# Dummy matmuls into PSUM bank 2 that keep TensorE active through the routing phase, before the expert matmuls

A Trainium2 kernel in raw Bass, reviewed for correctness before it was run.

## The reference

~~~python
import math
import jax, jax.numpy as jnp
from jax import lax
import numpy as np
D_MODEL = 1024
BATCH = 1
SEQ = 128
DEPTH = 1
DEC_BATCH = 1
DEC_SEQ = 512
PAST_LEN = 256
GRID_W = 64
RET_HEADS = 4
RET_KD = D_MODEL // 8
RET_VD = D_MODEL // 4
RET_CHUNK = 128
DIFF_HEADS = 8
DIFF_HD = D_MODEL // 16
Q_BLOCK = 128
ROPE_BASE = 10000.0
N_GROUPS = 4
EXPERTS_PER_GROUP = 8
N_EXPERTS = N_GROUPS * EXPERTS_PER_GROUP
EXPERT_TOP_K = 2
EXPERT_FF = D_MODEL // 4
NORM_EPS = 1e-6
RET_QK_W = RET_HEADS * RET_KD
RET_V_W = RET_HEADS * RET_VD
DIFF_QK_W = DIFF_HEADS * 2 * DIFF_HD
DIFF_V_W = DIFF_HEADS * 2 * DIFF_HD
IN_WIDTHS = (RET_QK_W, RET_QK_W, RET_V_W, RET_V_W, DIFF_QK_W, DIFF_QK_W, DIFF_V_W, D_MODEL, D_MODEL)
IN_SPLITS = tuple(sum(IN_WIDTHS[:i + 1]) for i in range(len(IN_WIDTHS) - 1))
IN_W = sum(IN_WIDTHS)
kernel_name = 'hybrid_retention_diffattn_hmoe_diffusion_step'
F32 = jnp.float32
def rmsnorm(x, g):
    xf = x.astype(F32)
    y = xf * lax.rsqrt(jnp.mean(xf * xf, axis=-1, keepdims=True) + NORM_EPS)
    return (y * g.astype(F32)).astype(x.dtype)
def head_groupnorm(o, g):
    B, T = o.shape[0], o.shape[1]
    mu = jnp.mean(o, axis=-1, keepdims=True)
    d = o - mu
    y = d * lax.rsqrt(jnp.mean(d * d, axis=-1, keepdims=True) + NORM_EPS)
    return y.reshape(B, T, -1) * g.astype(F32)
def axial_rope(x):
    T, dh = x.shape[1], x.shape[-1]
    n_rows = T // GRID_W
    row = jnp.repeat(jnp.arange(n_rows), GRID_W).astype(F32)
    col = jnp.tile(jnp.arange(GRID_W), n_rows).astype(F32)
    axis_dim = dh // 2
    n_freq = axis_dim // 2
    inv = ROPE_BASE ** (-jnp.arange(n_freq, dtype=F32) / n_freq)
    def rot(part, pos):
        ang = pos[:, None] * inv[None, :]
        cos = jnp.cos(ang)[None, :, None, None, :]
        sin = jnp.sin(ang)[None, :, None, None, :]
        p1, p2 = part[..., :n_freq], part[..., n_freq:]
        return jnp.concatenate([p1 * cos - p2 * sin, p1 * sin + p2 * cos], axis=-1)
    xf = x.astype(F32)
    out = jnp.concatenate([rot(xf[..., :axis_dim], row), rot(xf[..., axis_dim:], col)], axis=-1)
    return out.astype(x.dtype)
def retention_chunkwise(q, k, v, log_gamma, s0):
    B, T, H, _ = q.shape
    dv = v.shape[-1]
    n = T // RET_CHUNK
    lg = log_gamma.astype(F32)
    pos = jnp.arange(RET_CHUNK, dtype=F32)
    rel = pos[:, None] - pos[None, :]
    intra = jnp.where(rel >= 0, jnp.exp(lg[:, None, None] * jnp.maximum(rel, 0.0)), 0.0)
    q_dec = jnp.exp(lg[:, None] * (pos + 1.0))[None]
    k_dec = jnp.exp(lg[:, None] * (RET_CHUNK - 1.0 - pos))[None]
    c_dec = jnp.exp(lg * RET_CHUNK)[None, :, None, None]
    def to_chunks(a):
        return a.astype(F32).reshape(B, n, RET_CHUNK, H, a.shape[-1]).swapaxes(0, 1)
    def step(s, qkv):
        qc, kc, vc = qkv
        scores = jnp.einsum('bihd,bjhd->bhij', qc, kc) * intra
        o = (jnp.einsum('bhij,bjhe->bihe', scores, vc)
             + jnp.einsum('bihd,bhi,bhde->bihe', qc, jnp.broadcast_to(q_dec, (B, H, RET_CHUNK)), s))
        s = c_dec * s + jnp.einsum('bjhd,bhj,bjhe->bhde', kc, jnp.broadcast_to(k_dec, (B, H, RET_CHUNK)), vc)
        return s, o
    s_final, o = lax.scan(step, s0.astype(F32), (to_chunks(q), to_chunks(k), to_chunks(v)))
    return o.swapaxes(0, 1).reshape(B, T, H, dv), s_final
def diff_attention(q, k, v, lam):
    B, Tq, H, _, dh = q.shape
    nb = Tq // Q_BLOCK
    qb = q.reshape(B, nb, Q_BLOCK, H, 2, dh).swapaxes(0, 1)
    vf = v.astype(F32)
    scale = dh ** -0.5
    def block(qblk):
        s = jnp.einsum('bqhcd,bkhcd->bchqk', qblk, k).astype(F32) * scale
        p = jax.nn.softmax(s, axis=-1)
        a = p[:, 0] - lam * p[:, 1]
        return jnp.einsum('bhqk,bkhe->bqhe', a, vf)
    o = lax.map(block, qb)
    return o.swapaxes(0, 1).reshape(B, Tq, H, v.shape[-1])
def mixer(h, ctx, lam, lam_init, w_in, lg_f, lg_b, ret_norm_g, subln_g, w_ret_o, w_diff_o, w_o):
    B, T, _ = h.shape
    rq, rk, rv, rg, dq, dk, dv, gr, gd = jnp.split(h @ w_in, IN_SPLITS, axis=-1)
    rq = rq.reshape(B, T, RET_HEADS, RET_KD)
    rk = rk.reshape(B, T, RET_HEADS, RET_KD) * (RET_KD ** -0.5)
    rv = rv.reshape(B, T, RET_HEADS, RET_VD)
    dq = dq.reshape(B, T, DIFF_HEADS, 2, DIFF_HD)
    dk = dk.reshape(B, T, DIFF_HEADS, 2, DIFF_HD)
    dv = dv.reshape(B, T, DIFF_HEADS, 2 * DIFF_HD)
    if ctx is None:
        s0_f = jnp.zeros((B, RET_HEADS, RET_KD, RET_VD), F32)
        s0_b = s0_f
        q_att, k_att, v_att = dq, dk, dv
    else:
        ctx_k, ctx_v, s0_f, s0_b = ctx
        q_att = axial_rope(dq)
        k_att = jnp.concatenate([axial_rope(dk), ctx_k.astype(dk.dtype)], axis=1)
        v_att = jnp.concatenate([dv, ctx_v.astype(dv.dtype)], axis=1)
    o_f, s_f = retention_chunkwise(rq, rk, rv, lg_f, s0_f)
    o_b, s_b = retention_chunkwise(rq[:, ::-1], rk[:, ::-1], rv[:, ::-1], lg_b, s0_b)
    o_r = head_groupnorm(o_f + o_b[:, ::-1], ret_norm_g)
    ret_out = (jax.nn.silu(rg.astype(F32)) * o_r).astype(h.dtype) @ w_ret_o
    o_d = diff_attention(q_att, k_att, v_att, lam)
    o_d = (o_d * lax.rsqrt(jnp.mean(o_d * o_d, axis=-1, keepdims=True) + NORM_EPS)
           * subln_g.astype(F32) * (1.0 - lam_init))
    diff_out = o_d.reshape(B, T, DIFF_V_W).astype(h.dtype) @ w_diff_o
    merged = jax.nn.sigmoid(gr) * ret_out + jax.nn.sigmoid(gd) * diff_out
    return merged @ w_o, dk, dv, s_f, s_b
def hier_moe(h, rgw, rgb, rew, reb, wg, wu, wd):
    B, T, D = h.shape
    hf = h.reshape(B * T, D)
    p_grp = jax.nn.softmax((hf @ rgw + rgb).astype(F32), axis=-1)
    p_top, g_idx = lax.top_k(p_grp, 1)
    e_logits = (hf @ rew + reb).astype(F32).reshape(-1, N_GROUPS, EXPERTS_PER_GROUP)
    e_logits = jnp.take_along_axis(e_logits, g_idx[:, :, None], axis=1)[:, 0]
    e_top, e_idx = lax.top_k(jax.nn.softmax(e_logits, axis=-1), EXPERT_TOP_K)
    w = p_top * e_top / jnp.sum(e_top, axis=-1, keepdims=True)
    gidx = g_idx * EXPERTS_PER_GROUP + e_idx
    combine = jnp.einsum('nk,nke->ne', w, jax.nn.one_hot(gidx, N_EXPERTS, dtype=F32))
    a = jax.nn.silu(jnp.einsum('nd,edf->nef', hf, wg)) * jnp.einsum('nd,edf->nef', hf, wu)
    y = jnp.einsum('nef,efd->nd', a * combine[:, :, None].astype(a.dtype), wd)
    return y.reshape(B, T, D)
def trunk_layer(x, mod, ctx, lam, lam_init, n1, n2, w_in, lg_f, lg_b, ret_norm_g, subln_g,
                w_ret_o, w_diff_o, w_o, rgw, rgb, rew, reb, wg, wu, wd):
    sh1, sc1, g1, sh2, sc2, g2 = jnp.split(mod, 6, axis=-1)
    h = rmsnorm(x, n1) * (1.0 + sc1) + sh1
    mix, k_c, v_c, s_f, s_b = mixer(h, ctx, lam, lam_init, w_in, lg_f, lg_b, ret_norm_g, subln_g,
                                    w_ret_o, w_diff_o, w_o)
    x = x + g1 * mix
    h2 = rmsnorm(x, n2) * (1.0 + sc2) + sh2
    x = x + g2 * hier_moe(h2, rgw, rgb, rew, reb, wg, wu, wd)
    return x, k_c, v_c, s_f, s_b
def setup_inputs(seed: int = 0) -> dict:
    key = jax.random.key(seed)
    ks = jax.random.split(key, 32)
    def nrm(k, shape, s):
        return jax.random.normal(k, shape, F32) * s
    base_logit = jnp.log(2.0 ** (5.0 + jnp.arange(RET_HEADS, dtype=F32)) - 1.0)
    return {
        'x_prompt': nrm(ks[0], (BATCH, SEQ, D_MODEL), 1.0),
        'x_sample': nrm(ks[1], (DEC_BATCH, DEC_SEQ, D_MODEL), 1.0),
        'cache_diff_k': nrm(ks[2], (DEC_BATCH, DEPTH, PAST_LEN, DIFF_HEADS, 2, DIFF_HD), 1.0),
        'cache_diff_v': nrm(ks[3], (DEC_BATCH, DEPTH, PAST_LEN, DIFF_HEADS, 2 * DIFF_HD), 1.0),
        'state_ret_fwd': nrm(ks[4], (DEC_BATCH, DEPTH, RET_HEADS, RET_KD, RET_VD), 0.5),
        'state_ret_bwd': nrm(ks[5], (DEC_BATCH, DEPTH, RET_HEADS, RET_KD, RET_VD), 0.5),
        'c': nrm(ks[6], (DEC_BATCH, D_MODEL), 1.0),
        'c_ctx': nrm(ks[7], (D_MODEL,), 1.0),
        'w_ada': nrm(ks[8], (DEPTH, D_MODEL, 6 * D_MODEL), 0.5 * D_MODEL ** -0.5),
        'b_ada': nrm(ks[9], (DEPTH, 6 * D_MODEL), 0.01),
        'norm1_g': 1.0 + nrm(ks[10], (DEPTH, D_MODEL), 0.01),
        'norm2_g': 1.0 + nrm(ks[11], (DEPTH, D_MODEL), 0.01),
        'w_in': nrm(ks[12], (DEPTH, D_MODEL, IN_W), D_MODEL ** -0.5),
        'ret_decay_fwd': base_logit[None] + nrm(ks[13], (DEPTH, RET_HEADS), 0.1),
        'ret_decay_bwd': base_logit[None] + nrm(ks[14], (DEPTH, RET_HEADS), 0.1),
        'ret_norm_g': 1.0 + nrm(ks[15], (DEPTH, RET_V_W), 0.01),
        'diff_lambda_q1': nrm(ks[16], (DEPTH, DIFF_HD), 0.1),
        'diff_lambda_k1': nrm(ks[17], (DEPTH, DIFF_HD), 0.1),
        'diff_lambda_q2': nrm(ks[18], (DEPTH, DIFF_HD), 0.1),
        'diff_lambda_k2': nrm(ks[19], (DEPTH, DIFF_HD), 0.1),
        'diff_subln_g': 1.0 + nrm(ks[20], (DEPTH, 2 * DIFF_HD), 0.01),
        'w_ret_o': nrm(ks[21], (DEPTH, RET_V_W, D_MODEL), RET_V_W ** -0.5),
        'w_diff_o': nrm(ks[22], (DEPTH, DIFF_V_W, D_MODEL), DIFF_V_W ** -0.5),
        'w_o': nrm(ks[23], (DEPTH, D_MODEL, D_MODEL), D_MODEL ** -0.5),
        'router_group_w': nrm(ks[24], (DEPTH, D_MODEL, N_GROUPS), D_MODEL ** -0.5),
        'router_group_b': nrm(ks[25], (DEPTH, N_GROUPS), 0.01),
        'router_expert_w': nrm(ks[26], (DEPTH, D_MODEL, N_EXPERTS), D_MODEL ** -0.5),
        'router_expert_b': nrm(ks[27], (DEPTH, N_EXPERTS), 0.01),
        'moe_w_gate': nrm(ks[28], (DEPTH, N_EXPERTS, D_MODEL, EXPERT_FF), D_MODEL ** -0.5),
        'moe_w_up': nrm(ks[29], (DEPTH, N_EXPERTS, D_MODEL, EXPERT_FF), D_MODEL ** -0.5),
        'moe_w_down': nrm(ks[30], (DEPTH, N_EXPERTS, EXPERT_FF, D_MODEL), EXPERT_FF ** -0.5),
        'final_norm_g': 1.0 + nrm(ks[31], (D_MODEL,), 0.01),
    }
def reference(x_prompt, x_sample, cache_diff_k, cache_diff_v, state_ret_fwd, state_ret_bwd, c, c_ctx,
              w_ada, b_ada, norm1_g, norm2_g, w_in, ret_decay_fwd, ret_decay_bwd, ret_norm_g,
              diff_lambda_q1, diff_lambda_k1, diff_lambda_q2, diff_lambda_k2, diff_subln_g,
              w_ret_o, w_diff_o, w_o, router_group_w, router_group_b, router_expert_w, router_expert_b,
              moe_w_gate, moe_w_up, moe_w_down, final_norm_g):
    xp, xs = x_prompt, x_sample
    silu_ctx = jax.nn.silu(c_ctx)
    silu_c = jax.nn.silu(c)
    ks_l, vs_l, sf_l, sb_l = [], [], [], []
    for l in range(DEPTH):
        lam_init = 0.8 - 0.6 * math.exp(-0.3 * l)
        lam = (jnp.exp(jnp.sum(diff_lambda_q1[l].astype(F32) * diff_lambda_k1[l].astype(F32)))
               - jnp.exp(jnp.sum(diff_lambda_q2[l].astype(F32) * diff_lambda_k2[l].astype(F32))) + lam_init)
        lg_f = jax.nn.log_sigmoid(ret_decay_fwd[l].astype(F32))
        lg_b = jax.nn.log_sigmoid(ret_decay_bwd[l].astype(F32))
        shared = (lam, lam_init, norm1_g[l], norm2_g[l], w_in[l], lg_f, lg_b, ret_norm_g[l], diff_subln_g[l],
                  w_ret_o[l], w_diff_o[l], w_o[l], router_group_w[l], router_group_b[l],
                  router_expert_w[l], router_expert_b[l], moe_w_gate[l], moe_w_up[l], moe_w_down[l])
        mod_p = silu_ctx @ w_ada[l] + b_ada[l]
        mod_s = (silu_c @ w_ada[l] + b_ada[l])[:, None, :]
        xp, k_c, v_c, s_f, s_b = trunk_layer(xp, mod_p, None, *shared)
        ks_l.append(k_c)
        vs_l.append(v_c)
        sf_l.append(s_f.astype(xp.dtype))
        sb_l.append(s_b.astype(xp.dtype))
        ctx = (cache_diff_k[:, l], cache_diff_v[:, l], state_ret_fwd[:, l], state_ret_bwd[:, l])
        xs, _, _, _, _ = trunk_layer(xs, mod_s, ctx, *shared)
    y_prompt = rmsnorm(xp, final_norm_g)
    y_sample = rmsnorm(xs, final_norm_g)
    new_diff_k = jnp.stack(ks_l, axis=1)
    new_diff_v = jnp.stack(vs_l, axis=1)
    new_ret_fwd = jnp.stack(sf_l, axis=1)
    new_ret_bwd = jnp.stack(sb_l, axis=1)
    return (y_prompt, y_sample, new_diff_k, new_diff_v, new_ret_fwd, new_ret_bwd)
_drawn_inputs = setup_inputs
def setup_inputs(seed=0):
    import zlib
    import numpy as np
    out = dict(_drawn_inputs(seed))
    spreads = {}
    factors = {'state_ret_fwd': 3.983,
     'state_ret_bwd': 4.076,
     'norm1_g': 4.864,
     'norm2_g': 6.699,
     'ret_norm_g': 8.0,
     'diff_lambda_q1': 3.787,
     'diff_lambda_q2': 4.562,
     'diff_lambda_k2': 3.753,
     'diff_subln_g': 8.0,
     'router_group_b': 8.0,
     'router_expert_b': 8.0,
     'final_norm_g': 5.79}
    for name, (base, spread) in spreads.items():
        noise = np.random.default_rng([zlib.crc32(name.encode()), seed]).standard_normal(out[name].shape)
        drawn = base * np.exp(spread * noise) if base else spread * noise
        out[name] = __import__('jax').numpy.asarray(drawn.astype(out[name].dtype))
    for name, factor in factors.items():
        out[name] = (out[name] * factor).astype(out[name].dtype)
    return out
~~~

## The kernel before

This version passed the check below.

Parts that the change does not touch are left out, as marked.

~~~python
from contextlib import ExitStack
import numpy as np
import concourse.bass as bass
from concourse import mybir
F32 = mybir.dt.float32
F32R = mybir.dt.float32r
BF16 = mybir.dt.bfloat16
I32 = mybir.dt.int32
U32 = mybir.dt.uint32
ALU = mybir.AluOpType
ACT = mybir.ActivationFunctionType
AXX = mybir.AxisListType.X
P = 128
D = 1024
KC = D // P
HK = KC // 2
NT = 5
PT = NT - 1
N512 = 512
N256 = 256
RH, RK, RV = 4, 128, 256
AH, DH = 8, 64
CTX = 256
KEYS = 512 + CTX
GRP, EPG, NE, FF = 4, 8, 32, 256
BLK = 64
PAIRS = NE // 2
OVER = 20
SLOTS = (NE + OVER) * BLK
NPAIR = (NE + OVER) // 2
NOWHERE = 4096
EPS = 1e-6
BIG = 1e30
def host_constants():
# ... lines 35 to 37 left out
    parts = {}
    parts["ident"] = np.eye(P, dtype=np.float32)
    parts["rel_f"] = np.maximum(rel, 0)
    parts["rel_b"] = np.maximum(-rel, 0)
# ... lines 42 to 52 left out
    parts["sin"] = np.sin(ang)
    parts = {k: parts[k] for k in ("rel_f", "rel_b", "on_f", "on_b", "pos_f", "pos_b", "ident", "kpos", "sel", "cos", "sin")}
    main = np.concatenate([np.asarray(v, np.float32) for v in parts.values()], 1)
    at, off = 0, {}
# ... lines 57 to 67 left out
    tile, choice = np.tile(np.arange(NT), 2)[None, :], np.repeat(np.arange(2), NT)[None, :]
# ... lines 69 to 79 left out
def build(nc, a, o, coff, roff, nconst, nroute):
    ctx = ExitStack()
    with ctx:
        sem_names = {}
        def sem(name):
            s = ctx.enter_context(nc.semaphore(name))
            sem_names[name] = s
            return s
        def sb(name, shape, dt=F32):
            return ctx.enter_context(nc.sbuf_tensor(name, shape, dt))
        KB = 256
# ... lines 91 to 97 left out
        def tiles(kb, t, n):
            return at(kb, t * n).rearrange("p (t n) -> p t n", t=t)
        setup_n = coff["ident"][0]
        const, const0 = sb("const", [P, nconst - setup_n]), at(20, setup_n)
        def C(k):
# ... lines 103 to 147 left out
        decay_e = at(65, 8 * P).rearrange("p (h n) -> p h n", h=8)
        x1 = tiles(0, NT, D)
        g1_rows = tiles(20, 2, D)
        merge_t = at(76, N512)
# ... lines 152 to 160 left out
        R = lambda k: route[:, roff[k][0]:roff[k][1]]
# ... lines 162 to 246 left out
        ps = ctx.enter_context(nc.psum_tensor("ps", [P, 8, N512], F32))
        B = lambda i: ps[:, i, :]
# ... lines 249 to 252 left out
        h2_dram = nc.dram_tensor("h2_rows", [NT * P, D], F32).ap()
        gates_dram = nc.dram_tensor("gates", [2, P, NT, D], F32).ap()
        y_dram = nc.dram_tensor("y_rows", [2 * NT * P, D], F32).ap()
        mod_dram = nc.dram_tensor("mod_rows_dram", [2, 6 * D], F32).ap()
# ... lines 257 to 259 left out
        SECTIONS = ["rq", "rk", "rv0", "rv1", "dq0", "dk0", "dv0", "rg0", "rg1", "gr0", "gr1", "gd0", "gd1", "dq1", "dk1", "dv1",
                    "wr0", "wr1", "wd0", "wd1", "wo0", "wo1"]
        UNITS = [(s, kh) for s in SECTIONS for kh in range(2)]
        unit_at = {u: i for i, u in enumerate(UNITS)}
        LEFT = lambda s: {"wr": "o", "wd": "od", "wo": "m"}.get(s[:2], "h")
# ... lines 265 to 271 left out
        FIRST_BANK = (0, 1, 3, 4, 5)
        STAY = {s: FIRST_BANK for s in ("rk", "rv0", "rv1")}
        STAY.update({s: (2, 3, 4, 5, 6) for s in ("rg0", "rg1", "dq1", "dk1", "dv1", "wd0", "wd1", "wo0")})
        STAY["wo1"] = (0, 1, 2, 0, 1)
        plan = []
        dense = []
# ... lines 278 to 333 left out
        UPDATES = [("b", 3), ("b", 2), ("b", 1), ("f", PT), ("b", PT), ("f", 0), ("f", 1), ("f", 2)]
# ... lines 335 to 417 left out
        for item in with_left("m", "wo0"):
            emit(item)
            if item == ("mm", "wo0", 1, 1):
                plan.append(("B",))
        last = [("mm", "wo1", 0, 0), ("cv", len(UNITS) - 1), ("mm", "wo1", 1, 0), ("R", 0, 0), ("mm", "wo1", 2, 0), ("L", 0, 0),
                ("mm", "wo1", 0, 1), ("mm", "wo1", 1, 1), ("R", 0, 1), ("R", 1, 0), ("mm", "wo1", 3, 0),
                ("L", 0, 1), ("L", 1, 0), ("Q", 0),
                ("mm", "wo1", 2, 1), ("R", 1, 1), ("R", 2, 0), ("N", 0), ("mm", "wo1", 4, 0), ("L", 1, 1), ("L", 2, 0), ("Q", 1),
                ("mm", "wo1", 3, 1), ("R", 2, 1), ("R", 3, 0), ("N", 1), ("mm", "wo1", 4, 1), ("L", 2, 1), ("Q", 2), ("Q", 3),
                ("R", 3, 1), ("N", 2), ("L", 3, 0), ("Q", 4), ("R", 4, 0), ("R", 4, 1), ("L", 3, 1), ("N", 3), ("L", 4, 0), ("L", 4, 1), ("N", 4)]
        for item in last:
            if item[0] == "mm":
                put_dense(*item)
            else:
                plan.append(item)
        where = {(item[:3] if item[0] == "mm" else item): n for n, item in enumerate(dense)}
        index = {item: n for n, item in enumerate(dense)}
        def final_engine(n):
# ... lines 436 to 477 left out
        for e in plan:
            if e[0] == "gate":
                spill_at[e[1:]] = len(spill_at)
        last_of = {s: where[("mm", s, PT)] for s in SECTIONS[1:]}
        unit_end = {n: unit_at[(item[1], item[3])] for n, item in enumerate(dense) if item[0] == "mm" and item[2] == PT}
        end_of = {i: n for n, i in unit_end.items()}
# ... lines 484 to 497 left out
        RET = [PT, 0, 1, 2, 3]
# ... lines 499 to 558 left out
        def _(sp):
# ... lines 560 to 630 left out
            def keys_out(half):
                c0 = N512 * half
                wait_freed(sp, where[("mm", f"dk{half}", PT)])
                sp.dma_start(o["out_k"][0, 0].rearrange("t h c d -> t (h c d)")[:, c0:c0 + N512], dk[:, PT, :]).then_inc(st_kv[half], 16)
            def values_out(half):
                c0 = N512 * half
                wait_freed(sp, where[("mm", f"dv{half}", PT)])
                sp.dma_start(o["out_v"][0, 0].rearrange("t h d -> t (h d)")[:, c0:c0 + N512], dv[:, PT, :]).then_inc(st_kv[half], 16)
            def gate_out(s, t):
# ... lines 640 to 653 left out
            def residual():
# ... lines 655 to 659 left out
                for t in range(NT):
                    src = a["x_prompt"][0] if t == PT else a["x_sample"][0][t * P:(t + 1) * P, :]
                    sp.dma_start(x1[:, t, :], src).then_inc(ld_x1, 16)
                for s in range(2):
                    sp.dma_start(g1_rows[:, s, :], mod_dram[s, 2 * D:3 * D].partition_broadcast(P)).then_inc(ld_x1, 16)
# ... lines 665 to 678 left out
            for e in plan:
# ... lines 680 to 706 left out
                elif e[0] == "dense":
# ... lines 708 to 735 left out
                    elif n == last_of["wr1"]:
                        sp.wait_ge(pe_dense, n + 1)
                        sp.dma_start(gd_t, gates_dram[1]).then_inc(ld_gd, 16)
                    elif n == last_of["wo1"]:
                        sp.wait_ge(pe_dense, n + 1)
                        load_gate_up(2, 2)
                    elif item == ("mm", "wo1", PT, 0):
                        sp.wait_ge(pe_dense, n + 1)
                        load_down(2, 2)
# ... lines 745 to 819 left out
        def _(pe):
            ident = C("ident")
            pe.wait_ge(ld_const, 16)
            pe.wait_ge(dve_set, 1)
            pe.transpose(B(7)[:, 0:57], rows[0:57, :], ident[0:57, 0:57]).then_inc(pe_set, 1)
            def ada(i):
                k = i % KC
# ... lines 827 to 829 left out
                for j in range(4):
                    mm = pe.matmul(B(7)[32 * j:32 * j + 32, :], ccol[:, k, :], ada_place[i % 2][:, j * N512:(j + 1) * N512],
                                   start=(i == KC + 12), stop=False, skip_group_check=True)
                mm.then_inc(pe_ada, 1)
            def ada_total(r):
# ... lines 835 to 837 left out
                for s in range(2):
                    for j in range(4):
                        mm = pe.matmul(B(7)[32 * j:32 * j + 32, :], pick[:, 32 * s:32 * s + 32], ada_sum[r - 1][s][:, j * N512:(j + 1) * N512],
                                       start=(r == 1 and s == 0), stop=(s == 1), skip_group_check=True)
                mm.then_inc(pe_ada, 1)
            def mod_columns(r):
# ... lines 844 to 848 left out
                for m in range(4):
                    mm = pe.transpose(B(2)[:, m * P:(m + 1) * P], mod_rows[:, r, m * P:(m + 1) * P], ident)
                mm.then_inc(pe_modT, 1)
            def normalised_transposes(tiles_of):
                for j in range(2 * tiles_of.start, 2 * tiles_of.stop):
# ... lines 854 to 857 left out
                    for k in range(4):
                        mm = pe.transpose(B(FIRST_BANK[j % 4])[:, k * P:(k + 1) * P], xn[:, t, (4 * half + k) * P:(4 * half + k + 1) * P], ident)
                    mm.then_inc(pe_xnT, 1)
            def chunk(c):
# ... lines 862 to 871 left out
            def select(c):
# ... lines 873 to 875 left out
                for m in range(4):
                    mm = pe.matmul(B(2)[:, 2 * m:2 * m + 2], mod_rows[:, c % 2, m * P:(m + 1) * P], C("sel"),
                                   start=(m == 0), stop=(m == 3), skip_group_check=True)
                mm.then_inc(pe_select, 1)
            def first_products(c, tiles_of):
# ... lines 881 to 884 left out
                for t in tiles_of:
                    for k in (2 * c, 2 * c + 1):
                        if t == 0:
                            pe.wait_ge(x_split, k + 1)
                        for j, (x, w) in enumerate(((x_hi, w_hi), (x_hi, w_lo), (x_lo, w_hi))):
                            mm = pe.matmul(B(FIRST_BANK[t]), x[:, t, k * P:(k + 1) * P], w[u][:, k % HK, :],
                                           start=(k == 0 and j == 0), stop=(k == KC - 1 and j == 2), skip_group_check=True)
                    if c == 3 or (c == 1 and t == PT):
                        mm.then_inc(pe_first, 1)
# ... lines 894 to 906 left out
            def dense_item(n):
# ... lines 908 to 920 left out
                if item[0] == "mm":
# ... lines 922 to 929 left out
                    for k in range(HK):
                        kk = HK * kh + k
                        for j, (x, w) in enumerate(((x_hi, w_hi), (x_hi, w_lo), (x_lo, w_hi))):
                            mm = pe.matmul(out, x[:, t, kk * P:(kk + 1) * P], w[w_buf(i)][:, k, :],
                                           start=(begins and k == 0 and j == 0), stop=(k == HK - 1 and j == 2 and (kh == 1 or s not in STAY)),
                                           skip_group_check=True)
                else:
                    _, what, t, half = item
                    if what == "prep":
# ... lines 939 to 947 left out
                        else:
                            pe.wait_ge(ld_ctx[hf], 32)
                            wait_freed(pe, where[("mm", f"dk{hf}", PT)])
                            src = [ctx_k[:, 0, c0:c0 + P], ctx_k[:, 1, c0:c0 + P], dk[:, PT, c0:c0 + P], dq[:, PT, c0:c0 + P]]
                    else:
# ... lines 953 to 962 left out
                    for k in range(4):
                        mm = pe.transpose(out[:, k * P:(k + 1) * P], src[k], ident)
                mm.then_inc(pe_dense, 1)
            def update(e):
# ... lines 967 to 974 left out
                for i in range(2):
                    h = 2 * half + i
                    mm = pe.matmul(B(b)[:, i * RV:(i + 1) * RV], ks[:, u % 2, h * P:(h + 1) * P],
                                   rv[:, t, h * RV:(h + 1) * RV], start=(i == 0), stop=(i == 1), skip_group_check=True)
                mm.then_inc(pe_u, 1)
            def router_transposes(t, part):
# ... lines 981 to 983 left out
                elif t < 2 and part == 0:
                    wait_freed(pe, where[("mm", "wo0", PT)])
                for k in range(HK * part, HK * part + HK):
                    mm = pe.transpose(B(3 + 2 * part + t % 2)[:, (k % 4) * P:(k % 4 + 1) * P], x1[:, t, k * P:(k + 1) * P], ident)
                mm.then_inc(pe_x1t, 1)
            def logits_of(t, part):
# ... lines 990 to 993 left out
                if t == PT and part == 0:
                    wait_freed(pe, where[("mm", "wo1", 2)])
                pe.wait_ge(x1t_read, 2 * t + part + 1)
                for k in range(HK * part, HK * part + HK):
                    mm = pe.matmul(logit_out(t), x1T[t % 2][:, k, :], rw_scaled[:, 1 if t == PT else 0, k, :],
                                   start=(k == 0 and t in (0, PT)), stop=(k == KC - 1 and t >= NT - 2), skip_group_check=True)
                if part:
                    mm.then_inc(pe_logits, 1)
            n_rt = n_sc = n_o = 0
            for e in plan:
# ... lines 1004 to 1011 left out
                elif e[0] == "LB":
                    pe.wait_ge(w_prep, 4)
                    pe.wait_ge(mixed_ready, len(steps))
                    pe.wait_ge(pv_read, len(steps))
                    pe.matmul(B(7)[:, 256:256 + 72], R("ones"), shift_sum.rearrange("p s n -> p (s n)"), start=True, stop=True).then_inc(pe_lb, 1)
                elif e[0] == "ada" and not on_vector(e[1]):
                    ada(e[1])
# ... lines 1019 to 1024 left out
                elif e[0] == "RT":
                    t = e[1]
                    if n_rt:
                        pe.wait_ge(rt_read, n_rt)
                    if n_rt == 0:
                        pe.wait_ge(mod_cols, 2)
                    for h in range(RH):
                        pe.transpose(B(2)[:, h * P:(h + 1) * P], rq[:, t, h * P:(h + 1) * P], ident)
                    for h in range(RH):
                        mm = pe.transpose(B(3)[:, h * P:(h + 1) * P], rk[:, t, h * P:(h + 1) * P], ident)
                    mm.then_inc(pe_rt, 1)
                    n_rt += 1
                elif e[0] == "SC":
                    n_sc += 1
                    pe.wait_ge(rt_read, n_sc)
                    pe.wait_ge(u_read, order[e][0])
                    if n_sc > 1:
                        pe.wait_ge(sc_masked, n_sc - 1)
                    for h in range(RH):
                        mm = pe.matmul(B(4)[:, h * P:(h + 1) * P], rkT[:, h * P:(h + 1) * P], rqT[:, h * P:(h + 1) * P],
                                       start=(h == 0), stop=(h == RH - 1), skip_group_check=True)
                    mm.then_inc(pe_sc, 1)
                elif e[0] == "O":
                    t = e[1]
                    n_o += 1
                    pe.wait_ge(sc_masked, n_o)
                    if n_o > 1:
                        pe.wait_ge(o_read, n_o - 1)
                    if t != PT:
                        pe.wait_ge(q_scaled, t + 1)
                        pe.wait_ge(ld_state, 32)
                        pe.wait_ge(u_read, 6 if t == 0 else 10 + 2 * t)
                    for h in range(RH):
                        out = B(5 + h // 2)[:, (h % 2) * RV:(h % 2 + 1) * RV]
                        mm = pe.matmul(out, sm[:, h * P:(h + 1) * P], rv[:, t, h * RV:(h + 1) * RV],
                                       start=(h % 2 == 0), stop=(t == PT and h % 2 == 1), skip_group_check=True)
                        if t != PT:
                            pe.matmul(out, qf[:, h * P:(h + 1) * P], state_f[:, h * RV:(h + 1) * RV],
                                      start=False, stop=False, skip_group_check=True)
                            mm = pe.matmul(out, qb[:, h * P:(h + 1) * P], states_b[:, t, h * RV:(h + 1) * RV],
                                           start=False, stop=(h % 2 == 1), skip_group_check=True)
                    mm.then_inc(pe_o, 1)
                elif e[0] == "S":
                    s = e[1]
                    h, t = steps[s]
                    if t == 0:
                        wait_freed(pe, where[("T4", "prep", h, 2)])
                    if s == len(steps) // 2:
                        wait_freed(pe, where[("mm", "dv1", PT)])
                    if s:
                        pe.wait_ge(exp_done, 2 * s)
                    else:
                        wait_freed(pe, where[("mm", "rg1", PT)])
                        pe.wait_ge(sc_masked, NT)
                        pe.wait_ge(rt_read, NT)
                        pe.wait_ge(u_read, 2 * len(UPDATES))
                        pe.wait_ge(o_read, NT)
                    spans = [(0, 0, N512), (1, 0, N512), (0, N512, KEYS), (1, N512, KEYS)] if t < PT else [(0, 0, P), (1, 0, P)]
                    for c, lo, hi in spans:
                        r = slice(c * DH, (c + 1) * DH)
                        keys = kT[h % 2][r, lo:hi] if t < PT else kT[h % 2][r, KEYS:KEYS + P]
                        mm = pe.matmul(score[c][:, lo:hi], qT[h % 2][r, t * P:(t + 1) * P], keys,
                                       start=True, stop=True, skip_group_check=True)
                    mm.then_inc(pe_scores, 1)
                elif e[0] == "AT":
                    s = e[1]
                    h, t = steps[s]
                    pe.wait_ge(mixed_ready, s + 1)
                    if s:
                        pe.wait_ge(at_read, s)
                        if t == PT:
                            pe.wait_ge(pv_read, s)
                    else:
                        pe.wait_ge(o_read, NT)
                        pe.wait_ge(u_read, 2 * len(UPDATES))
                    for k in range(6 if t < PT else 1):
                        if s and k == 4:
                            pe.wait_ge(pv_read, s)
                        mm = pe.transpose(B(6 + k // 4)[:, (k % 4) * P:(k % 4 + 1) * P], mixed[:, k * P:(k + 1) * P], ident)
                    mm.then_inc(pe_at, 1)
                elif e[0] == "PV":
                    s = e[1]
                    h, t = steps[s]
                    c0 = P * (h % 4)
                    pe.wait_ge(at_read, s + 1)
                    if s:
                        pe.wait_ge(pv_read, s)
                    if t == 0:
                        wait_freed(pe, where[("mm", f"dv{h // 4}", PT)])
                    if t == PT:
                        mm = pe.matmul(pv_out, mixedT[s % 2][:, 0:P], dv[:, PT, c0:c0 + P], start=True, stop=True)
                    else:
                        for k in range(6):
                            v = dv[:, k, c0:c0 + P] if k < 4 else ctx_v[:, k - 4, c0:c0 + P]
                            mm = pe.matmul(pv_out, mixedT[s % 2][:, k * P:(k + 1) * P], v, start=(k == 0), stop=(k == 5))
                    mm.then_inc(pe_pv, 1)
            pe.wait_ge(route_a, 1)
            pe.wait_ge(route_d, 2)
            any_of = lambda lo, hi: any_b[:, lo * NE:hi * NE]
            pe.matmul(B(3)[:, 0:NT * NE], before_b, any_of(0, NT), start=True, stop=False, skip_group_check=True)
            for t in range(1, NT):
                for u in range(t):
                    mm = pe.matmul(B(3)[:, t * NE:(t + 1) * NE], ones_b, any_of(u, u + 1), start=False,
                                   stop=(t == NT - 1 and u == t - 1), skip_group_check=True)
            mm.then_inc(pe_rank, 1)
            for t in range(NT):
                mm = pe.matmul(B(4)[:, 0:NE], ones_b, any_of(t, t + 1), start=(t == 0), stop=(t == NT - 1))
            mm.then_inc(pe_rank, 1)
            def places(out, of, value, n):
                for x in range(2 * NT):
                    for i in range(2):
                        mm = pe.matmul(out[BLK * i:BLK * (i + 1), 0:n], of[:, x, :], value(x, i),
                                       start=(x == 0), stop=(x == 2 * NT - 1), skip_group_check=True)
                mm.then_inc(pe_table, 1)
            halves = lambda v: v.rearrange("p (n i) -> p i n", i=2)
            pe.wait_ge(route_a, 3)
            pe.wait_ge(route_d, 4)
            places(B(5), hot_rank, lambda x, i: hot_row[:, x, 0:2, :].rearrange("p v (n i) -> p i v n", i=2)[:, i, :, :], 2 * PAIRS)
            pe.wait_ge(route_d, 5)
            places(B(6), hot_rank, lambda x, i: halves(hot_row[:, x, 2, :])[:, i, :], PAIRS)
            pe.wait_ge(route_d, 6)
            places(B(7), hot_rank_f, lambda x, i: halves(hot_w[:, x, :])[:, i, :], PAIRS)
            def gathered(slot):
                for k in range(KC):
                    mm = pe.transpose(B(k // 4)[:, (k % 4) * P:(k % 4 + 1) * P],
                                      xg[:, slot, :].rearrange("p (q k) -> p k q", k=KC)[:, k, :], ident)
                return mm
            def gate_up(slot, e0, bank_at, ks=range(KC)):
                for k in ks:
                    for i in range(2):
                        mm = pe.matmul(B(bank_at)[BLK * i:BLK * (i + 1), :].rearrange("p (g f) -> p g f", g=2), xgT[slot][:, k, BLK * i:BLK * (i + 1)],
                                       w_gu[e0 + i][:, :, k, :], start=(k == 0), stop=(k == KC - 1))
                return mm
            def hidden(slot):
                for k in range(2):
                    mm = pe.transpose(B(4)[:, k * P:(k + 1) * P], act_a[:, slot, k * P:(k + 1) * P], ident)
                return mm
            def down(slot, e0):
                for n in range(2):
                    for k in range(2):
                        for i in range(2):
                            mm = pe.matmul(B(5 + n)[BLK * i:BLK * (i + 1), :], act_aT[slot][:, k, BLK * i:BLK * (i + 1)],
                                           w_dn[e0 + i][:, k, n * N512:(n + 1) * N512], start=(k == 0), stop=(k == 1))
                return mm
            def pair_gathered(p, par, turn):
                pe.wait_ge(ld_xg[par], 16 * turn + 16)
                pe.wait_ge(xt_read, p)
                gathered(par).then_inc(pe_xt, 1)
            def pair(p, par, slot, turn, wturn, first=False, last=False):
                for i in range(2):
                    pe.wait_ge(ld_gu[slot + i], 32 * wturn + 32)
                pe.wait_ge(xt_read, p + 1)
                if p == 3:
                    pe.wait_ge(ld_chunk[0], 32 + 64)
                if first:
                    gate_up(par, slot, 2 + par, range(HK)).then_inc(pe_chunk, 1)
                gate_up(par, slot, 2 + par, range(HK if first else 0, KC)).then_inc(pe_gu, 1)
                if first:
                    pe.wait_ge(route_d, 7)
                    places(B(7)[:, 64:], hot_rank_o, lambda x, i: by_block[:, x, :, :].rearrange("p v (n i) -> p i v n", i=2)[:, i, :, :],
                           3 * OVER // 2)
                if not last:
                    pair_gathered(p + 1, 1 - par, turn + par)
                pe.wait_ge(gu_act, p + 1)
                hidden(par).then_inc(pe_aT, 1)
                pe.wait_ge(aT_read, p + 1)
                for i in range(2):
                    pe.wait_ge(ld_dn[slot + i], 16 * wturn + 16)
                if not first:
                    pe.wait_ge(y_d, p)
                down(par, slot).then_inc(pe_dn, 1)
            pe.wait_ge(idx_ready, 1)
            pe.wait_ge(ld_xg[0], 16)
            gathered(0).then_inc(pe_xt, 1)
            for p in range(PAIRS - 1):
                pair(p, p % 2, 2 * (p % 3), p // 2, p // 3, first=(p == 0))
            p = PAIRS - 1
            for i in (0, 1):
                pe.wait_ge(ld_gu[i], 32 * (p // 3) + 32)
            pe.wait_ge(xt_read, p + 1)
            for half in range(2):
                if half:
                    pe.wait_ge(ld_rest, 32 + 64)
                mm = gate_up(1, 0, 3, range(HK * half, HK * half + HK))
            mm.then_inc(pe_gu, 1)
            pe.wait_ge(gu_act, p + 1)
            hidden(1).then_inc(pe_aT, 1)
            pe.wait_ge(aT_read, p + 1)
            for i in (0, 1):
                pe.wait_ge(ld_dn[i], 16 * (p // 3) + 16)
            pe.wait_ge(y_d, p)
            down(1, 0).then_inc(pe_dn, 1)
            n_over = pe.value_load(n_ov[0:1, 0:1], min_val=0, max_val=OVER)
            with pe.If(n_over > 0):
                pe.wait_ge(y_d, PAIRS)
                with pe.Fori(0, OVER // 2) as j:
                    with pe.If(n_over > 2 * j):
                        pe.wait_ge(ov_x, 16 * j + 16)
                        gathered(0).then_inc(ov_xt, 1)
                        pe.wait_ge(ov_xr, j + 1)
                        pe.wait_ge(ov_w, 96 * j + 96)
                        gate_up(0, 0, 2).then_inc(ov_gu, 1)
                        pe.wait_ge(ov_act, j + 1)
                        hidden(0).then_inc(ov_aT, 1)
                        pe.wait_ge(ov_ar, j + 1)
                        down(0, 0).then_inc(ov_dn, 1)
                        pe.wait_ge(ov_y, j + 1)
                        pe.sem_inc(ov_take, 1)
                    with pe.Else():
                        pe.nop()
            with pe.Else():
                pe.nop()
            def second_rows(t):
                pe.wait_ge(ld_y[t], 16 + 32)
                for n in range(2):
                    pe.matmul(B(2 * t % 8 + n), ident, y2[:, t, n * N512:(n + 1) * N512], start=True, stop=False, skip_group_check=True)
            def last_rows(t):
                for n in range(2):
                    c = slice(n * N512, (n + 1) * N512)
                    pe.wait_ge(y_split, split_before + n + 1)
                    for y in (y_high, y_low):
                        mm = pe.matmul(B(2 * t % 8 + n), last_hot[:, t * P:(t + 1) * P], y[:, 0, c], start=False, stop=(y is y_low), skip_group_check=True)
                mm.then_inc(pe_sum, 1)
            second_rows(0)
            second_rows(1)
            last_rows(0)
            last_rows(1)
            pe.wait_ge(y_d, PAIRS)
            for t in range(2, PT):
                second_rows(t)
                last_rows(t)
            pe.wait_ge(x2_ready, 1)
            second_rows(PT)
            last_rows(PT)
        @block.scalar
        def _(act):
            act.wait_ge(ld_rows, 16 * 7)
            act.activation(rows_t[0:16, :], rows[0:16, :], ACT.Tanh, scale=0.5).then_inc(act_set, 1)
            for t in range(NT):
                act.wait_ge(ld_x[t], 16)
                if t:
                    act.wait_ge(ssq_ready, t)
                act.activation(square_t, xn[:, t, :], ACT.Square, accum_out=ssq[:, t:t + 1]).then_inc(ssq_ready, 1)
            def decay_logs():
                act.wait_ge(dve_set, 3)
                act.activation(dec_e[:], dec_n[:], ACT.Exp, scale=-1.0).then_inc(act_set, 1)
                act.wait_ge(dve_set, 4)
                act.activation(dec_e[:], dec_n[:], ACT.Ln).then_inc(act_set, 1)
            def decay_tables():
                act.wait_ge(dve_set, 5)
                for h in range(8):
                    fw = h < 4
                    act.activation(decay_e[:, h, :], C("rel_f" if fw else "rel_b"), ACT.Exp, scale=lg[:, h:h + 1])
                    act.activation(q_dec[:, h, :], C("pos_f" if fw else "pos_b"), ACT.Exp, scale=lg[:, h:h + 1])
                act.activation(kd[:], dec_n[:], ACT.Exp)
                act.activation(cd[:], lg[:], ACT.Exp, scale=float(P))
                act.activation(lam_s[:], lam_s[:], ACT.Exp).then_inc(act_set, 1)
            def high_weights(i):
                act.wait_ge(ld_w[w_buf(i)], 16 * w_turn(i))
                act.copy(w_hi[w_buf(i)][:], w_raw[w_buf(i)]).then_inc(w_rounded, 1)
            def rows_of_chunk(c):
                act.wait_ge(pe_chunk, c + 1)
                if c >= 2:
                    act.wait_ge(pe_select, c - 1)
                act.copy(mod_rows[:, c % 2, :], B(6 + c % 2)).then_inc(chunk_rows, 1)
            def high_chunk(c):
                whole, high, _ = left["h"]
                act.wait_ge(chunk_cols, c + 1)
                if c == 0:
                    act.wait_ge(xnT_a, NT)
# ... lines 1295 to 1325 left out
            def dense_item(n):
                item = dense[n]
                src = B(bank[n])
                if item[0] == "T4":
# ... lines 1330 to 1344 left out
                    else:
# ... lines 1346 to 1349 left out
                        elif what == "od":
                            if t == 0:
                                wait_freed(act, where[("mm", "wr1", PT)])
                            ins = scale_copy(left["od"][0][:, t, N512 * half:N512 * (half + 1)], src, cols[:, 24:25])
                        else:
# ... lines 1355 to 1394 left out
            def high_part(what, t, half):
                wait_freed(act, where[("T4", what, t, half)])
                c = slice(N512 * half, N512 * (half + 1))
                act.copy(left[what][1][:, t, c], left[what][0][:, t, c]).then_inc(x_rounded, 1)
            for e in plan:
# ... lines 1400 to 1411 left out
                elif e[0] == "Q":
                    t = e[1]
                    act.wait_ge(x1_ready, x1_done[t])
                    if t:
                        act.wait_ge(squares, t)
                    act.activation(x1_square, x1[:, t, :], ACT.Square, accum_out=ssq[:, t:t + 1]).then_inc(squares, 1)
                elif e[0] == "R":
                    t, part = e[1:]
# ... lines 1420 to 1537 left out
            for t in range(NT):
                act.wait_ge(x2_ready, t + 1)
                act.activation(y2[:, t, :], x1[:, t, :], ACT.Square, accum_out=ssq[:, t:t + 1]).then_inc(squares, 1)
                if t:
                    scaled_out(t - 1)
            scaled_out(NT - 1)
        @block.vector
        def _(dve):
# ... lines 1546 to 1657 left out
            def dense_item(n):
                item = dense[n]
                src = B(bank[n])
                if item[0] == "T4":
# ... lines 1662 to 1670 left out
                    else:
                        if what == "od" and t == 0:
                            wait_freed(dve, where[("mm", "wr1", PT)])
                        ins = dve.tensor_scalar(left[what][0][:, t, N512 * half:N512 * (half + 1)], src,
                                                cols[:, 24:25] if what == "od" else 0.5, None, ALU.mult)
# ... lines 1676 to 1717 left out
                elif kind == "wo":
# ... lines 1719 to 1725 left out
                    wait_freed(dve, n)
                    dve.tensor_tensor(x1[:, t, c], x1[:, t, c], merge_t, ALU.add).then_inc(x1_ready, 1)
            def rope(s, t):
                wait_freed(dve, index[("mm", s, t, 1)])
# ... lines 1730 to 1746 left out
            def router_input(t):
# ... lines 1748 to 1756 left out
                i = 1 if t == PT else 0
                link(dve.tensor_tensor(h2[t], x1[:, t, :], scale2[:, i, :], ALU.mult))
                dve.wait_ge(roots, t + 1)
                dve.scalar_tensor_tensor(out=h2[t], in0=h2[t], scalar=rstd[:, t:t + 1], in1=shift2[:, i, :],
# ... lines 1761 to 2009 left out
            def pair(p, par, turn, first=False):
# ... lines 2011 to 2013 left out
                pair_rows(p, par, turn, first=first)
            pair(0, 0, 0, first=True)
            pair(1, 1, 0, first=True)
            with dve.Fori(1, PAIRS // 2) as i:
                for par in range(2):
# ... lines 2019 to 2041 left out
            def first_rows(t):
                dve.wait_ge(ld_y[t], 16 + 32)
                link(dve.tensor_tensor(x1[:, t, :], x1[:, t, :], y1[:, t, :], ALU.add))
            def last_sum(t):
                dve.wait_ge(pe_sum, t + 1)
                dve.tensor_tensor(x1[:, t, :], x1[:, t, :], psf[:, (2 * t % 8) * N512:(2 * t % 8 + 2) * N512], ALU.add).then_inc(x2_ready, 1)
            def scaled_by_norm(t):
                dve.wait_ge(x2_ready, t + 1)
                dve.tensor_tensor(y1[:, t, :], x1[:, t, :], fin_row, ALU.mult).then_inc(fin_scaled, 1)
            first_rows(0)
            first_rows(1)
# ... lines 2053 to 2059 left out
        def _(pool):
# ... lines 2061 to 2073 left out
            def keys(u):
                dirn, t = UPDATES[u]
                if u == 0:
                    pool.wait_ge(dve_set, 6)
                    pool.wait_ge(mod_cols, 2)
                    pool.wait_ge(st_mod, 16 * 8)
                wait_freed(pool, where[("mm", "rv1", PT)])
                if u >= 2:
                    pool.wait_ge(pe_u, 2 * (u - 1))
# ... lines 2083 to 2167 left out
_INS = ["x_prompt", "x_sample", "cache_diff_k", "cache_diff_v", "state_ret_fwd", "state_ret_bwd", "c", "c_ctx", "w_ada",
# ... lines 2169 to 2172 left out
_OUTS = [("out_p", (1, 128, D)), ("out_s", (1, 512, D)), ("out_k", (1, 1, 128, AH, 2, DH)), ("out_v", (1, 1, 128, AH, 2 * DH)),
         ("out_ret_f", (1, 1, RH, RK, RV)), ("out_ret_b", (1, 1, RH, RK, RV))]
def kernel(**inputs):
# ... lines 2176 to 2181 left out
    a = {k[3:]: nc.dram_tensor(k, v.shape, F32, kind="ExternalInput").ap() for k, v in arrays.items()}
    o = {n: nc.dram_tensor(n, shape, F32, kind="ExternalOutput").ap() for n, shape in _OUTS}
# ... lines 2184 to 2187 left out
~~~

## The change

While routing is computed on the other engines, TensorE waits several times and its clock can fall back to the slow state before the expert matmuls start. The change adds a helper `busy(n)` that runs `n` full-width identity matmuls on data already resident in SBUF and discards the result in PSUM bank 2. Calls are placed in front of the routing waits, between the table builds, and after the first gathered transpose. One `wait_freed` on the last dense product in bank 2 precedes the first burst.

~~~diff
--- before.py
+++ after.py
@@ -1117,8 +1117,13 @@
                         for k in range(6):
                             v = dv[:, k, c0:c0 + P] if k < 4 else ctx_v[:, k - 4, c0:c0 + P]
                             mm = pe.matmul(pv_out, mixedT[s % 2][:, k * P:(k + 1) * P], v, start=(k == 0), stop=(k == 5))
                     mm.then_inc(pe_pv, 1)
+            def busy(n):
+                for _ in range(n):
+                    pe.matmul(B(2), ident, x1[:, 0, 0:N512], start=True, stop=True)
+            wait_freed(pe, where[("mm", "wo1", 2)])
+            busy(12)
             pe.wait_ge(route_a, 1)
             pe.wait_ge(route_d, 2)
             any_of = lambda lo, hi: any_b[:, lo * NE:hi * NE]
             pe.matmul(B(3)[:, 0:NT * NE], before_b, any_of(0, NT), start=True, stop=False, skip_group_check=True)
@@ -1136,13 +1141,16 @@
                         mm = pe.matmul(out[BLK * i:BLK * (i + 1), 0:n], of[:, x, :], value(x, i),
                                        start=(x == 0), stop=(x == 2 * NT - 1), skip_group_check=True)
                 mm.then_inc(pe_table, 1)
             halves = lambda v: v.rearrange("p (n i) -> p i n", i=2)
+            busy(2)
             pe.wait_ge(route_a, 3)
             pe.wait_ge(route_d, 4)
             places(B(5), hot_rank, lambda x, i: hot_row[:, x, 0:2, :].rearrange("p v (n i) -> p i v n", i=2)[:, i, :, :], 2 * PAIRS)
+            busy(1)
             pe.wait_ge(route_d, 5)
             places(B(6), hot_rank, lambda x, i: halves(hot_row[:, x, 2, :])[:, i, :], PAIRS)
+            busy(2)
             pe.wait_ge(route_d, 6)
             places(B(7), hot_rank_f, lambda x, i: halves(hot_w[:, x, :])[:, i, :], PAIRS)
             def gathered(slot):
                 for k in range(KC):
@@ -1195,8 +1203,9 @@
                 down(par, slot).then_inc(pe_dn, 1)
             pe.wait_ge(idx_ready, 1)
             pe.wait_ge(ld_xg[0], 16)
             gathered(0).then_inc(pe_xt, 1)
+            busy(1)
             for p in range(PAIRS - 1):
                 pair(p, p % 2, 2 * (p % 3), p // 2, p // 3, first=(p == 0))
             p = PAIRS - 1
             for i in (0, 1):
~~~

## The check

The check is the build for the chip, then a run in the instruction-level simulator with its race detector on. The run must end, and the outputs must be finite and agree with the reference within bounds. The ways it can end:

A. it passes
B. a data race: two accesses to the same memory (SBUF, PSUM or DRAM) that nothing orders, a PSUM bank conflict among them
C. a semaphore race: a wait that different increments can meet, or an increment or clear that is not ordered with a wait and can change what the wait sees
D. deadlock or hang: instructions wait on each other for ever, whether the build finds the cycle, the simulator stops, or the run times out
E. NaN or inf turns up in an output or on the way
F. wrong values: finite, but they differ from the reference by more than the check allows
G. a read of memory that was never written or still holds another tile's data, or an access out of bounds
H. the build refuses the kernel: no space, an operand or instruction that the hardware rules do not allow, or a check of the builder such as low-precision accumulation
I. the chip stops the program with an error

## The review, before the run

**What each call does.** Every `busy` matmul reads `ident` and `x1[:, 0, 0:N512]` and writes all 512 columns of `B(2)` on all 128 partitions with `start=True, stop=True`. No increment is attached, so no semaphore count changes.

**Operands (safe).**
- `ident` lies in the permanent part of the constants, since `setup_n = coff["ident"][0]`, and later phases still use it.
- `x1` tile 0 is complete: TensorE has already transposed it in `router_transposes(0, …)`.
- The visible next writer of `x1[:, 0, :]` is `first_rows(0)`. It comes after the expert pairs, so `pe_gu` and its successors order it behind every `busy` call.
- fp32 identity by fp32 data, 512 columns, one bank is the same form that `second_rows` uses.

**Later bursts (safe on bank 2 if its earlier readers are done).**
- `busy(2)`, `busy(1)`, `busy(2)` sit between products into banks 3 to 7.
- `busy(1)` after `gathered(0)` leaves banks 0 and 1 alone.
- The next owner of bank 2 is `gate_up(par, slot, 2 + par, …)` with `par = 0`. It runs on the same engine later in order and begins with `start=(k == 0)`.

**First burst: who last owned bank 2?** The new line is `wait_freed(pe, where[("mm", "wo1", 2)])`. `STAY["wo1"] = (0, 1, 2, 0, 1)` puts tile 2 of `wo1` in bank 2, and `where` keeps the later half. That wait therefore covers the evacuation of that dense product.

`logits_of` contains the same wait: `if t == PT and part == 0: wait_freed(pe, where[("mm", "wo1", 2)])`. The definition of `logit_out` is not shown, but this wait makes sense only if `logit_out(PT)` lies in bank 2.
- `wo1` tiles 3 and 4 finish later in banks 0 and 1, so a claim on those banks would wait on them instead.
- Banks 3 to 6 hold the router transposes.
- The flags agree. `start=(k == 0 and t in (0, PT))` and `stop=(… t >= NT - 2)` give tiles 0 to 3 one group and the prompt tile its own group.

So the last writer of bank 2 before the burst is the logits product for tile 4, not `wo1`.

**Order at that point.** The plan ends `("L", 4, 0), ("L", 4, 1), ("N", 4)`. On TensorE, `L 4 1` raises `pe_logits` to 5. The new wait has already been met inside `L 4 0`, so it holds nothing. `busy(12)` then issues directly and overwrites bank 2.

The reader of the prompt-tile logits, on VectorE or ScalarE, can start only once `pe_logits` reaches 5. No semaphore makes TensorE wait for that read. The waits that would cover it, `pe.wait_ge(route_a, 1)` and `pe.wait_ge(route_d, 2)`, come after the burst. In the old version they stood directly between the logits and the next matmul.

The read and the twelve writes are therefore unordered on the same bank and the same bytes. The Trainium skill's PSUM page says a TensorE write against a Vector or Scalar read in one bank and quadrant collides even at different columns, so a narrow logits slice would not help. If the burst lands first, the logits become columns of `x1` tile 0, and the prompt tokens are routed by garbage. A race detector should report the missing order before any value is compared.

**Deadlock and build.** The added wait is on an event already reached, and nothing waits on the dummies. The earlier group in bank 2 is closed by `stop` at `k == KC - 1`. No space is allocated.

**Least trust:** `busy(12)` ahead of the `route_a` and `route_d` waits. Moving the burst behind a semaphore that marks the prompt logits as read, or onto a bank with no pending reader, would close it.

Chances: A 11%, B 81%, C 1%, D 1%, E 1%, F 3%, G 1%, H 1%, I 0%.

Forecast: B

## The result

The version failed with a data race.

~~~text
PsumBankConflict: PSUM bank conflict (core 0): DVE READ(ps) and the earlier PE WRITE(ps) both use PSUM bank 2, partitions 0-31, and nothing orders them: the earlier instruction is PE instruction #3766 and engine DVE is only synchronized with PE instructions through #3754. Two engines may not access one 2048-byte PSUM bank within the same 32-partition quadrant at the same time, reads included and whether or not their bytes overlap (here partitions 0-127 on PE and 0-127 on DVE): the bank is one single-ported RAM per partition and the hardware does not arbitrate. On trn2 the NEFF runs to completion and NRT reports TRAINIUM_NC_ERROR_TYPE_PSUM_COLLISION (NRT_EXEC_COMPLETED_WITH_ERR, code 1004), a colliding read can return corrupted data and a colliding Activation or DVE write is mostly dropped; measured for every pairing of a PE write, an Activation read or write and a DVE read or write in one block, clean across quadrants and across banks. Order the two with a semaphore wait, or put them on different banks. (neuron-cc's scheduler fences such pairs, in a pass concourse does not run; Tile serializes the accesses to each PSUM bank.)
Prior Instruction I-5153 :  PE Matmult out=[dt.float32@ps_set+1024:[[4096, 128], [1, 512]]] in=[dt.float32@arena_set:[[53760, 128], [1, 512]], dt.float32@const_set:[[388, 128], [1, 128]]] start_tensor_calc=True stop_tensor_calc=True tile_size=(128, 128) tile_position=(0, 0) 
Current Instruction I-8865 : DVE TensorScalarPtr wait:S[roots]>=5 out=[dt.float32@const_set+276:[[388, 128], [1, 36]]] in=[dt.float32@ps_set+1168:[[4096, 128], [1, 36]], dt.float32@rstd_set+4:[[5, 128], [1, 1]], dt.float32@const_set+348:[[388, 128], [1, 36]]] op0=AluOpType.mult reverse0=False op1=AluOpType.add reverse1=False apply_transpose=False is_tensor_scalar_addr=False is_scalar_tensor_tensor=True is_tensor_tensor_scan=False negate_second_output=False  update:S[dve_chain]++1
~~~

## The repair

A later version passed the same check. Against the failing version:

~~~diff
--- before.py
+++ after.py
@@ -1114,20 +1114,20 @@
                     if t == PT:
                         mm = pe.matmul(pv_out, mixedT[s % 2][:, 0:P], dv[:, PT, c0:c0 + P], start=True, stop=True)
                     else:
                         for k in range(6):
                             v = dv[:, k, c0:c0 + P] if k < 4 else ctx_v[:, k - 4, c0:c0 + P]
                             mm = pe.matmul(pv_out, mixedT[s % 2][:, k * P:(k + 1) * P], v, start=(k == 0), stop=(k == 5))
                     mm.then_inc(pe_pv, 1)
             def busy(n):
                 for _ in range(n):
-                    pe.matmul(B(2), ident, x1[:, 0, 0:N512], start=True, stop=True)
-            wait_freed(pe, where[("mm", "wo1", 2)])
+                    pe.matmul(B(0), ident, x1[:, 0, 0:N512], start=True, stop=True)
+            wait_freed(pe, where[("mm", "wo1", 3)])
             busy(12)
             pe.wait_ge(route_a, 1)
             pe.wait_ge(route_d, 2)
             any_of = lambda lo, hi: any_b[:, lo * NE:hi * NE]
             pe.matmul(B(3)[:, 0:NT * NE], before_b, any_of(0, NT), start=True, stop=False, skip_group_check=True)
             for t in range(1, NT):
                 for u in range(t):
                     mm = pe.matmul(B(3)[:, t * NE:(t + 1) * NE], ones_b, any_of(u, u + 1), start=False,
                                    stop=(t == NT - 1 and u == t - 1), skip_group_check=True)
@@ -1198,19 +1198,18 @@
                 pe.wait_ge(aT_read, p + 1)
                 for i in range(2):
                     pe.wait_ge(ld_dn[slot + i], 16 * wturn + 16)
                 if not first:
                     pe.wait_ge(y_d, p)
                 down(par, slot).then_inc(pe_dn, 1)
             pe.wait_ge(idx_ready, 1)
             pe.wait_ge(ld_xg[0], 16)
             gathered(0).then_inc(pe_xt, 1)
-            busy(1)
             for p in range(PAIRS - 1):
                 pair(p, p % 2, 2 * (p % 3), p // 2, p // 3, first=(p == 0))
             p = PAIRS - 1
             for i in (0, 1):
                 pe.wait_ge(ld_gu[i], 32 * (p // 3) + 32)
             pe.wait_ge(xt_read, p + 1)
             for half in range(2):
                 if half:
                     pe.wait_ge(ld_rest, 32 + 64)
~~~

## Which parts matter

Each of these was run through the same check:

- only the part of the repair at lines 1123 to 1124 (from `pe.matmul(B(2), ident, x1[:, 0, 0:N512], start=True, stop=True)`) of the failing version: failed with a data race ("PsumBankConflict: PSUM bank conflict (core 0): Activation READ(ps) and the earlier PE WRITE(ps) both use PSUM bank 0, partitions 0-31, and nothing orders them: the earlier instruction is PE instruction #3856 and engine Activation is only synchronized with PE instructions through #3855. Two engines may not access one 2048-byte PSUM bank within the same 32-partition quadrant at the same time, reads included and whether or not their bytes overlap (here partitions 0-127 on PE and 0-127 on Activation): the bank is one single-ported RAM per partition and the h")
- only the part of the repair at lines 1207 to 1207 (from `busy(1)`) of the failing version: failed with a data race, as before

## Why

**The fault.** The lines at fault are `pe.matmul(B(2), ident, x1[:, 0, 0:N512], start=True, stop=True)` and `busy(12)`, placed ahead of `pe.wait_ge(route_a, 1)` and `pe.wait_ge(route_d, 2)`. At that point bank 2 still holds the prompt tile's router logits, which VectorE has not read.

**Reading the message.**
- The PE write is `ps_set+1024` with 512 columns. A bank is 512 fp32, so this is all of bank 2. Its operands are 512 columns at the start of the arena and 128 columns at the start of `const`, which fit `x1[:, 0, 0:N512]` and `ident`. This is a `busy` matmul.
- The DVE read is `ps_set+1168` with 36 columns. 1168 − 1024 = 144 = 4 × 36, and 36 is `GRP` + `NE` = 4 + 32. The scalar operand is `rstd_set+4`. So this read takes the logits of tile 4, the prompt tile `PT`.

**Order of events.**
- On TensorE the plan ends with `("L", 4, 0), ("L", 4, 1), ("N", 4)`. The last logits product raises `pe_logits` to 5.
- `wait_freed(pe, where[("mm", "wo1", 2)])` follows. It covers an older owner of bank 2, and TensorE already met the same wait inside `logits_of` for `PT`. It therefore holds nothing back, and the twelve matmuls issue.
- VectorE reaches its read only after `S[roots]>=5`.
- The tool says DVE is synchronized with PE through #3754 and names #3766, twelve later. That fits #3754 being the last logits product and #3766 the twelfth dummy, if only matmuls are numbered in between. The printout does not confirm that numbering.
- In the simulator the write came first, so columns 144 to 179 of `x1` tile 0 had replaced the logits. The race check stopped the run before any value was compared.

**The repair.** Two lines remove this fault. The helper now writes `B(0)`, and the wait becomes `wait_freed(pe, where[("mm", "wo1", 3)])`. `STAY["wo1"] = (0, 1, 2, 0, 1)` puts tile 3 in bank 0 as its last dense owner. The wait orders the burst after that product is drained, and the passing run of the complete repair reported no unordered reader of bank 0. This is a cure: the helper no longer writes the bank with a pending reader.

Removing `busy(1)` after `gathered(0)` has no part in the original fault. The run with that removal alone failed as before.

The bank move makes some change at that call necessary, and the repair removes it. `gathered(0)` writes `B(k // 4)`, banks 0 and 1. The run with the move alone failed on an Activation read of bank 0 against PE #3856, with Activation synchronized only through #3855. That fits the dummy directly after the last gathered transpose. In bank 2 the same call clobbered nothing that is shown. The complete repair passed.

**Not settled.**
- Whether the new `wait_freed` on tile 3 is itself needed, since it and the bank change were run only together.
- Whether keeping bank 2 and moving `busy(12)` below the `route_a` and `route_d` waits would pass: not run.
- Where the logits of tiles 0 to 3 lie, because `logit_out` is left out.

## On a chip

It can do harm on a chip, depending on timing. By the Trainium skill's PSUM page, a TensorE write overlapping a VectorE read in one bank and quadrant ends the run with error 1004 and can corrupt the read. By the code, even without an overlap in time, a burst that lands first replaces the prompt logits with columns of `x1`, so the prompt tokens would be routed by wrong numbers.

## The review in hindsight

The deciding step was not to accept `wait_freed(pe, where[("mm", "wo1", 2)])` as proof that bank 2 was free. The review found the same wait inside `logits_of` for `PT`, inferred that the prompt logits were the bank's newer owner, and noted that TensorE had already met the wait, so it "holds nothing". The tool confirmed the bank and the prompt tile, and named VectorE, one of the two readers the review had allowed.

That `logit_out(PT)` is in bank 2 was an inference from a guard, because the definition is left out. The review said so, and the offset 1168 = 2 × 512 + 144 in the message bears it out.

One gap is beside the suggested remedy, "onto a bank with no pending reader". It is right for the burst it names, but the helper has one bank for every call, and the review did not follow what another bank would mean for the other calls. The review did observe that the call after `gathered(0)` "leaves banks 0 and 1 alone", yet did not add that bank 0 would therefore be unusable for that call without a further wait. The run with only the bank move failed there.

## What to carry to other kernels

When a matmul is added whose result is thrown away, its output bank still needs an owner check: find every earlier writer of that bank whose data may still be unread or whose accumulation group may still be open, and look for a wait on TensorE, ahead of the new line, that can be met only after those readers have finished. A wait that was already met before the last writer ran proves nothing about that writer's reader. When a helper is called from several places, repeat the check at every call, and again for every call when the helper moves to another bank. A throwaway write to a bank with a pending reader in the same 32-partition quadrant can collide with that read even if the columns are disjoint.
